# A change to a kernel

A Trainium2 kernel in Tile for eight cores. Each change is traced through the code before it is run; then its result is given, and at the end why.

## The inputs

From the reference program:

~~~python
D_MODEL = 1024
BATCH = 1
SEQ = 256
DEPTH = 2
GRID_W = 64
CTX_LEN = 256
N_MOD = 9
D_FF = 2816
GLA_HEADS = 4
GLA_DK = 64
GLA_DV = 128
GLA_GATE_RANK = 16
GLA_TAU = 16.0
GLA_CHUNK = 64
FOURIER_GROUPS = 4
FOURIER_CH = 128
MLA_HEADS = 8
MLA_NOPE = 64
MLA_ROPE = 32
MLA_V = 64
MLA_Q_RANK = 384
MLA_KV_RANK = 256
ROPE_BASE = 10000.0
Q_BLOCK = 128
N_BRANCH = 3
BRANCH_W = 512
EPS = 1e-6
IN_SPLIT = (
    ('gla_q', GLA_HEADS * GLA_DK),
    ('gla_k', GLA_HEADS * GLA_DK),
    ('gla_v', GLA_HEADS * GLA_DV),
    ('gla_g', GLA_HEADS * GLA_DV),
    ('gla_a_f', GLA_GATE_RANK),
    ('gla_a_b', GLA_GATE_RANK),
    ('fourier', FOURIER_GROUPS * FOURIER_CH),
    ('mla_cq', MLA_Q_RANK),
    ('mla_ckv', MLA_KV_RANK),
    ('mla_kr', MLA_ROPE),
    ('gates', N_BRANCH * D_MODEL),
)
D_IN = sum(s for _, s in IN_SPLIT)
kernel_name = 'hybrid_gla_fnet_mla_macaron'
_drawn_inputs = setup_float32
def setup_float32(seed: int = 0) -> dict:
    key = jax.random.key(0)
    ks = jax.random.split(key, 21)
    L, D = DEPTH, D_MODEL
    def nrm(k, shape, scale=1.0):
        return scale * jax.random.normal(k, shape, jnp.float32)
    return {
        'x': nrm(ks[0], (BATCH, SEQ, D)),
        'c': nrm(ks[1], (BATCH, D)),
        'ctx': nrm(ks[2], (BATCH, CTX_LEN, D)),
        'c_ctx': nrm(ks[3], (D,)),
        'w_mod': nrm(ks[4], (L, D, N_MOD * D), 0.5 * D ** -0.5),
        'b_mod': nrm(ks[5], (L, N_MOD * D), 0.01),
        'norm_pre': 1.0 + nrm(ks[6], (L, 3, D), 0.02),
        'norm_post': 1.0 + nrm(ks[7], (L, 3, D), 0.02),
        'ffn_w_gate': nrm(ks[8], (L, 2, D, D_FF), D ** -0.5),
        'ffn_w_up': nrm(ks[9], (L, 2, D, D_FF), D ** -0.5),
        'ffn_w_down': nrm(ks[10], (L, 2, D_FF, D), D_FF ** -0.5),
        'w_in': nrm(ks[11], (L, D, D_IN), D ** -0.5),
        'gla_w_decay': nrm(ks[12], (L, 2, GLA_GATE_RANK, GLA_HEADS * GLA_DK), GLA_GATE_RANK ** -0.5),
        'gla_b_decay': nrm(ks[13], (L, 2, GLA_HEADS * GLA_DK), 0.01),
        'gla_norm': 1.0 + nrm(ks[14], (L, GLA_DV), 0.02),
        'mla_q_norm': 1.0 + nrm(ks[15], (L, MLA_Q_RANK), 0.02),
        'mla_w_uq': nrm(ks[16], (L, MLA_Q_RANK, MLA_HEADS * (MLA_NOPE + MLA_ROPE)), MLA_Q_RANK ** -0.5),
        'mla_kv_norm': 1.0 + nrm(ks[17], (L, MLA_KV_RANK), 0.02),
        'mla_w_ukv': nrm(ks[18], (L, MLA_KV_RANK, MLA_HEADS * (MLA_NOPE + MLA_V)), MLA_KV_RANK ** -0.5),
        'w_branch': nrm(ks[19], (L, N_BRANCH, BRANCH_W, D), BRANCH_W ** -0.5),
        'w_out': nrm(ks[20], (L, D, D), D ** -0.5),
    }
def setup_float32(seed=0):
    import zlib
    import numpy as np
    out = dict(_drawn_inputs(seed))
    spreads = {}
    factors = {'b_mod': 2.719,
     'norm_pre': 3.586,
     'norm_post': 5.411,
     'gla_b_decay': 8.0,
     'gla_norm': 8.0,
     'mla_q_norm': 8.0,
     'mla_kv_norm': 8.0}
    for name, (base, spread) in spreads.items():
        noise = np.random.default_rng([zlib.crc32(name.encode()), seed]).standard_normal(out[name].shape)
        drawn = base * np.exp(spread * noise) if base else spread * noise
        out[name] = jnp.asarray(drawn.astype(out[name].dtype))
    for name, factor in factors.items():
        out[name] = (out[name] * factor).astype(out[name].dtype)
    return out
def setup_inputs():
    return {k: jnp.asarray(v).astype(jnp.bfloat16) for k, v in setup_float32(0).items()}
~~~

## The kernel

This version passes the check below. Parts that the changes do not touch are left out, as marked.

~~~python
# ... lines 1 to 3 stand in the diff
import concourse.bass as bass
from concourse import mybir
bf = mybir.dt.bfloat16
f32 = mybir.dt.float32
hf = mybir.dt.float16
AF = mybir.ActivationFunctionType
OP = mybir.AluOpType
AX = mybir.AxisListType
G8 = [list(range(8))]
EPS = 1e-6
CTX, LAT = 0, 1
def input_shard_spec():
    ax = ("core_a", "core_b", "hbm")
    return {
# ... lines 18 to 25 left out
        "mla_w_uq": (None, None, ax),
        "mla_w_ukv": (None, None, ax),
# ... lines 28 to 30 left out
def _tables():
    cols = {}
    parts = []
    def add(name, a):
# ... lines 35 to 46 left out
    same = (s // 64) == (t // 64)
# ... lines 48 to 50 left out
    add("maskF", np.tile(same & (so <= to), (1, 2)))
    add("maskB", np.tile(same & (so >= to), (1, 2)))
# ... lines 53 to 59 left out
    rows, colp = n // 64, n % 64
# ... lines 61 to 66 left out
    one = np.ones((64, 256))
# ... lines 68 to 80 left out
    for tt in range(2):
        add(f"Cn{tt}", np.cos(ph)[tt * 128:(tt + 1) * 128] / 16)
    for tt in range(2):
# ... lines 84 to 87 left out
    C, S = np.cos(pc) / math.sqrt(128), np.sin(pc) / math.sqrt(128)
    cc = np.concatenate([C[:, :64], S[:, :64], C[:, 64:], S[:, 64:]], 1).astype(np.float16)
    return cols, const, own, cc
def kernel(tc, ins, outs):
# ... lines 92 to 104 left out
    import contextlib
    with contextlib.ExitStack() as es:
        cp = es.enter_context(tc.sbuf_pool(name="cp", bufs=1))
# ... lines 108 to 110 left out
        def ps(dt=f32):
            return pp.tile([128, 512] if dt == f32 else [128, 1024], dt, name="ps", tag="ps")
        K = cp.tile([128, const_np.shape[1]], hf, name="K")
        def kt(name, r=128):
            a, w = cols[name]
# ... lines 116 to 122 stand in the diff
            nc.vector.tensor_scalar(clamp, src, -40.0, None, OP.max)
# ... lines 124 to 129 stand in the diff
            if after[0] is not None:
                tc.add_manual_dep(i.ins, after[0].ins.name, mybir.DependencyInfo(mybir.DependencyClass.Sync, mybir.DependencyReason.DATA), reason="load pacing")
            return i
        def load_mod(l, j):
            t = wp.tile([128, 3072], bf, name="wm", tag="wm", bufs=3)
            for q2 in range(2):
                ld(t[:, q2 * 1536:(q2 + 1) * 1536], ins["w_mod"][l, :, j * 3072 + q2 * 1536:j * 3072 + (q2 + 1) * 1536])
                yield 1.15
            return t
        def load_gu(l, j):
            g = wp.tile([128, 8, 352], bf, name="wg", tag="wg", bufs=2)
            u = wp.tile([128, 8, 352], bf, name="wu", tag="wu", bufs=2)
            for nm, t in (("ffn_w_gate", g), ("ffn_w_up", u)):
                for q2 in range(2):
                    ld(t[:, 4 * q2:4 * q2 + 4], ins[nm][l, j, 512 * q2:512 * q2 + 512].rearrange("(k p) f -> p k f", p=128))
                    yield 1.08
            return g, u
        def load_d(l, j):
            d = wp.tile([128, 3, 1024], bf, name="wd", tag="wd", bufs=2)
            for i in range(3):
                m = min(128, 352 - 128 * i)
                ld(d[0:m, i], ins["ffn_w_down"][l, j, 128 * i:128 * i + m])
                yield 0.72
            return d
        def load_c(l):
            W = ins["w_in"][l].rearrange("(k p) f -> p k f", p=128)
            wc = wp.tile([128, 8, 736], bf, name="wc", tag="wc", bufs=1)
            for q2 in range(4):
                sl = slice(2 * q2, 2 * q2 + 2)
                ld(wc[:, sl, 0:672], W[:, sl, 2080:2752])
                yield 0.96
            ld(wc[:, :, 704:736], W[:, :, 1536:1568])
# ... lines 162 to 168 left out
            later.append(rot)
            return wc
        wdec = wp.tile([33, 2, 128], bf, name="wdec")
        wuq = wp.tile([128, 6, 128], bf, name="wuq")
        wukv = wp.tile([128, 4, 128], bf, name="wukv")
        ccK = cp.tile([128, 128], hf, name="ccK")
        town = cp.tile([96, 2, 32], hf, name="town")
# ... lines 176 to 183 stand in the diff
            ld(vec2[10:12, 64:128], ins["gla_norm"][:, bass.ds(hq * 64, 64)])
            for dr in range(2):
                ld(wdec[16 * dr:16 * dr + 16, :, 64 * dr:64 * dr + 64], ins["gla_w_decay"][:, dr, :, bass.ds(hd * 64, 64)].rearrange("l r f -> r l f"))
                ld(wdec[32:33, :, 64 * dr:64 * dr + 64], ins["gla_b_decay"][:, dr:dr + 1, bass.ds(hd * 64, 64)].rearrange("l r f -> r l f"))
            ld(ccK[:], cc_d[:, bass.ds(hp * 128, 128)])
            ld(town[:, LAT], own_d[:, bass.ds(pid * 32, 32)])
        def small_ops():
            nc.gpsimd.tensor_copy(town[:, CTX], kt("own0", 96))
            ro = wuq[:, :, 96:128].rearrange("p k (a b c) -> p k a b c", a=2, b=2)
            ri = wuq[:, :, 64:96].rearrange("p k (a b c) -> p k a b c", a=2, b=2)
# ... lines 194 to 197 left out
        def load_z(l):
            W = ins["w_in"][l].rearrange("(k p) f -> p k f", p=128)
            wz = wp.tile([128, 8, 960], bf, name="wz", tag="wz", bufs=1)
            def dup(a, b):
                later.append(lambda: nc.gpsimd.tensor_copy(wz[:, :, a:a + 64], wz[:, :, b:b + 64]))
            ld(wz[:, :, 128:192], W[:, :, bass.ds(hd * 64 + 256, 64)])
            dup(192, 128)
            yield 0.73
            ld(wz[:, :, 256:320], W[:, :, bass.ds(pid * 64 + 512, 64)])
            yield 0.73
            ld(wz[:, :, 320:384], W[:, :, bass.ds(oth + 512, 64)])
            yield 0.73
            ld(wz[:, :, 0:64], W[:, :, bass.ds(hd * 64, 64)])
            dup(64, 0)
            yield 0.73
            ld(wz[:, :, 384:448], W[:, :, bass.ds(pid * 64 + 1024, 64)])
            yield 0.73
            L["z", l] = wz
            ld(wz[:, 0:4, 448:576], W[:, 0:4, bass.ds(hd * 128 + 1568, 128)])
            yield 0.73
            ld(wz[:, 4:8, 448:576], W[:, 4:8, bass.ds(hd * 128 + 1568, 128)])
            yield 0.73
            for b in range(3):
                for q2 in range(2):
                    ld(wz[:, 4 * q2:4 * q2 + 4, 576 + b * 128:704 + b * 128], W[:, 4 * q2:4 * q2 + 4, bass.ds(pid * 128 + 2752 + b * 1024, 128)])
                    yield 0.73
            return wz
        def load_out(l):
            wbac = wp.tile([128, 8, 128], bf, name="wbac", tag="wbac", bufs=1)
            wbb = wp.tile([64, 8, 128], bf, name="wbb", tag="wbb", bufs=1)
            ld(wbb[:], ins["w_branch"][l, 1].rearrange("(r p) f -> p r f", p=64))
            yield 0.73
            ld(wbac[0:64], ins["w_branch"][l, 0].rearrange("(r p) f -> p r f", p=64))
            yield 0.73
            ld(wbac[64:128], ins["w_branch"][l, 2].rearrange("(r p) f -> p r f", p=64))
            yield 0.73
            wo = wp.tile([128, 1024], bf, name="wo", tag="wo", bufs=1)
            ld(wo[:], ins["w_out"][l])
# ... lines 236 to 241 stand in the diff
                ld(K[:, lo:hi], const_d[:, lo:hi])
                yield (hi - lo) * 0.00072
            later.append(small_ops)
            return True
        L = {}
# ... lines 247 to 251 left out
        def enqueue(key, gen, dep=None):
            queue.append([key, gen, dep])
# ... lines 254 to 262 left out
        def finish_later():
            while later:
                f = later.pop(0)
                if f is not None:
# ... lines 267 to 280 left out
        def want(key):
            if key not in L:
                (item,) = [q for q in queue if q[0] == key]
                assert item[2] is None or uses.get(item[2][0], 0) >= item[2][1], key
# ... lines 285 to 296 left out
        cvec = cp.tile([128, 2], bf, name="cvec")
        ld(cvec[:, 0:1], ins["c_ctx"][:].unsqueeze(1))
        nc.scalar.dma_start(out=cvec[:, 1:2], in_=ins["c"][0].unsqueeze(1))
        nc.scalar.preload_act_table_set("natural_log_exp_and_others")
        L["m", 0, 0] = load_now(load_mod(0, 0))
        nident = cols["triF"][0]
        nc.scalar.dma_start(out=K[:, 0:nident], in_=const_d[:, 0:nident])
        vnorm = cp.tile([96, 128], bf, name="vnorm")
        vbias = [cp.tile([72, 128], bf, name=f"vbias{l}") for l in range(2)]
# ... lines 306 to 312 stand in the diff
        next(gu_first)
        next(gu_first)
        ident, half, eight, ones = kt("ident"), kt("half"), kt("eight"), kt("ones")
        identb = cp.tile([128, 128], bf, name="identb")
        nc.vector.tensor_copy(identb[:], ident)
        sgc = cp.tile([128, 4], f32, name="sgc")
        sigmoid(sgc[:, 0:2], sgc[:, 2:4], cvec[:])
        silc = cp.tile([128, 2], hf, name="silc")
        nc.vector.tensor_tensor(silc[:], sgc[:, 0:2], cvec[:], OP.mult)
        channel = {}
        def prepare(stream, token, **dsts):
# ... lines 324 to 326 left out
            for (n, d), sem in zip(dsts.items(), cc.sems):
# ... lines 328 to 330 left out
        def send(stream, n, src, lat=1.0, dur=1.46, **pat):
# ... lines 332 to 339 left out
        vn = cp.tile([128, 96], f32, name="vn")
        vb = [cp.tile([128, 72], f32, name=f"vb{l}") for l in range(2)]
# ... lines 342 to 348 left out
        def modulation(l, j, w):
# ... lines 350 to 352 left out
            ms = ap.tile([128, 48], f32, name="ms", tag="ms", bufs=2)
# ... lines 354 to 358 left out
        def coefficients(l, j, ma):
# ... lines 360 to 367 left out
            post = vn[:, 48 + 24 * l + 8 * j:56 + 24 * l + 8 * j].unsqueeze(2).to_broadcast([128, 8, 2])
# ... lines 369 to 373 left out
        def rsq(srcs, d, n, m=128):
            p = ps()
            for i, a in enumerate(srcs):
                nc.tensor.matmul(p[:, 0:n], lhsT=ones, rhs=a, start=(i == 0), stop=(i == len(srcs) - 1))
            r = ap.tile([128, n], f32, name=f"rs{n}", tag=f"rs{n}", bufs=2)
            nc.scalar.activation(r[0:m], p[0:m, 0:n], AF.Ln, bias=epsb[d][0:m])
            nc.scalar.activation(r[0:m], r[0:m], AF.Exp, scale=-0.5)
            return r
        def bk(r, k):
            return r[:].unsqueeze(1).to_broadcast([128, k, 32])
        X = []
        for s in range(2):
            X.append(cp.tile([128, 8, 32], f32, name=f"X{s}"))
# ... lines 387 to 389 left out
        pv = p[:, 0:512].rearrange("p (k s t) -> p s k t", k=8, s=2)
        for s in range(2):
            nc.vector.tensor_copy(X[s][:], pv[:, s])
        def pre_norm(s, coef):
            A, B, _ = coef(s)
            sq = ap.tile([128, 8, 32], bf, name="sq", tag="sq", bufs=2)
# ... lines 396 to 404 left out
        def prep_h(s):
            prepare(s, f"h{s}", hA=ap.tile([128, 8, 8, 32], hf, name=f"hA{s}", tag=f"hA{s}", bufs=1))
        def prep_mix(s, out):
            d = dict(hA=ap.tile([128, 8, 8, 32], hf, name=f"hA{s}", tag=f"hA{s}", bufs=1),
                     cA=ap.tile([128, 8, 8, 32], hf, name=f"cA{s}", tag=f"cA{s}", bufs=1))
            if out:
                d["bA"] = ap.tile([64, 8, 256], hf, name="bA", tag="bA", bufs=2)
                d["acA"] = ap.tile([128, 8, 256], hf, name="acA", tag="acA", bufs=2)
            prepare(s, f"x{s}", **d)
        def prep_rv(s):
            prepare(s, f"r{s}", rv=ap.tile([128, 8, 8, 32], hf, name=f"rv{s}", tag=f"rv{s}", bufs=1))
        def gather_h(s, h):
            return send(s, "hA", h[:], 1.6, repeat="R p k t -> S p R k t")
        def residual(s, coef, rv, scale_m, prep=None):
            _, _, Gc = coef(s)
            p = ps()
            for r in range(8):
                nc.tensor.matmul(p[:, 0:256], lhsT=scale_m, rhs=rv[:, r].rearrange("p k t -> p (k t)"), start=(r == 0), stop=(r == 7))
            pv = p[:, 0:256].rearrange("p (k t) -> p k t", k=8)
            sq = ap.tile([128, 8, 32], bf, name="sq", tag="sq", bufs=2)
            nc.scalar.activation(sq[:], pv, AF.Square)
            u = ap.tile([128, 8, 32], f32, name="u", tag="u", bufs=2)
            nc.vector.tensor_tensor(u[:], pv, Gc, OP.mult)
            if prep is not None:
                prep()
            yield 0.9, 0.5, False
            r = rsq([sq[:, k] for k in range(8)], 1024, 32)
            nc.vector.tensor_tensor(u[:], u[:], bk(r, 8), OP.mult)
# ... lines 433 to 438 stand in the diff
                    mm = lhs_list(2 * d2 + e)
                    for i, (a, b) in enumerate(mm):
# ... lines 441 to 454 stand in the diff
            acts = []
            def proj(ww, ft, m):
                o = ps()[0:m, 0:256]
                for k in range(8):
                    i = nc.tensor.matmul(o, lhsT=ww[:, k, ft * 128:ft * 128 + m], rhs=hA[:, :, k, :], start=(k == 0), stop=(k == 7))
                    if k == 0:
                        pace(i, 0.85)
# ... lines 462 to 484 stand in the diff
            used(("d", l, j))
            return rv
        def gather_c(l, s, h, wc):
            p = ps()
# ... lines 489 to 491 left out
                    nc.tensor.matmul(p[0:m, t * 32:t * 32 + 32], lhsT=wc[:, k, t * 128:t * 128 + m], rhs=h[:, k, :], start=(k == 0), stop=(k == 7))
            pv = p[:, 0:192].rearrange("p (t n) -> p t n", t=6)
            t5 = ap.tile([97, 32], hf, name="t5", tag="t5", bufs=2)
            nc.gpsimd.memset(t5[96:97, :], 1.0)
# ... lines 496 to 513 stand in the diff
            for k in range(8):
                i = nc.tensor.matmul(p[0:m, 0:256], lhsT=wz[:, k, c:c + m], rhs=hA[:, :, k, :], start=(k == 0), stop=(k == 7))
                if k == 0 and z_pace:
                    pace(i, z_pace)
            return p
        nrmv = [cp.tile([128, 6], f32, name=f"nrmv{l}") for l in range(2)]
        def vectors2():
            p = ps(bf)
# ... lines 522 to 529 stand in the diff
            kT = ap.tile([128, 256], hf, name=f"kT{s}", tag=f"kT{s}", bufs=1)
            p = ps()
            for t in range(2):
                nc.tensor.matmul(p[0:64, 0:256], lhsT=wukv[:, t, 0:64], rhs=cA[:, :, 3 + t, :], start=(t == 0), stop=(t == 1))
            nc.scalar.copy(kT[0:64, :], p[0:64, 0:256])
            nc.gpsimd.tensor_copy(kT[64:128, :].rearrange("p (r t) -> p r t", r=8), cA[64:128, :, 5, :])
            cK = ap.tile([128, 2, 256], hf, name="cK", tag="cK", bufs=1)
            nc.vector.tensor_copy(cK[:].rearrange("p k (r t) -> p k r t", r=8), cA[:, :, 3:5, :].rearrange("p r k t -> p k r t"))
            vS = ap.tile([128, 2, 64], hf, name=f"vS{s}", tag=f"vS{s}", bufs=1)
            p = ps()
            for tt in range(2):
                for t in range(2):
                    nc.tensor.matmul(p[:, tt * 64:tt * 64 + 64], lhsT=cK[:, t, tt * 128:(tt + 1) * 128], rhs=wukv[:, t, 64:128], start=(t == 0), stop=(t == 1))
            nc.scalar.copy(vS[:], p[:, 0:128].rearrange("p (a b) -> p a b", a=2))
            return kT, vS
        def mla(l, s, cA, wuq, kvs, dst):
            p = ps()
            for t in range(3):
                nc.tensor.matmul(p[:, 0:256], lhsT=wuq[:, t, :], rhs=cA[:, :, t, :], start=(t == 0), stop=(t == 2))
            qT = ap.tile([128, 256], hf, name="qT", tag="qT", bufs=1)
            nc.vector.tensor_tensor(qT[:], p[:, 0:256], kt(f"T{s}"), OP.mult)
            yield 0.33, 0.5, False
            nk = len(kvs) * 256
# ... lines 553 to 558 stand in the diff
                    nc.tensor.matmul(p[:, i * 256:(i + 1) * 256], lhsT=qT[:, qt * 128:(qt + 1) * 128], rhs=kT[:], start=True, stop=True)
# ... lines 560 to 571 stand in the diff
                    nc.tensor.transpose(p[:, t * 128:(t + 1) * 128], P[:, t * 128:(t + 1) * 128], ident)
                nc.vector.tensor_copy(pT[:, 0:nk // 128, qt * 128:(qt + 1) * 128], p[:, 0:nk].rearrange("p (a b) -> p a b", b=128))
                yield 0.06 * nk // 128, (0.6 if qt else 0.0), False
            p = ps()
            for t in range(nk // 128):
                nc.tensor.matmul(p[64:128, 0:256], lhsT=kvs[t // 2][1][:, t % 2, :], rhs=pT[:, t, :], start=(t == 0), stop=(t == nk // 128 - 1))
            nc.scalar.copy(dst[64:128, :], p[64:128, 0:256])
        def fourier(s, hA, wz):
            p = ztile(hA, wz, 448)
            xT = ap.tile([128, 256], hf, name="xT", tag="xT", bufs=1)
            nc.scalar.copy(xT[:], p[:, 0:256])
            yield 1.1, 0.6, False
            p = ps()
            for tt in range(2):
                nc.tensor.matmul(p[:, tt * 128:(tt + 1) * 128], lhsT=xT[:, tt * 128:(tt + 1) * 128], rhs=ccK[:], start=True, stop=True)
            a = ap.tile([128, 2, 128], hf, name="fa", tag="fa", bufs=1)
            nc.scalar.copy(a[:], p[:, 0:256].rearrange("p (a b) -> p a b", a=2))
            yield 0.12, 0.6, False
            p = ps()
            i = 0
            for tt in range(2):
                for c, nm in ((0, "Cn"), (64, "Sn")):
                    nc.tensor.matmul(p[0:64, 0:256], lhsT=a[:, tt, c:c + 64], rhs=kt(f"{nm}{tt}"), start=(i == 0), stop=(i == 3))
                    i += 1
            yb = ap.tile([64, 256], hf, name="yb", tag="yb", bufs=2)
            nc.scalar.copy(yb[:], p[0:64, 0:256])
# ... lines 598 to 628 stand in the diff
            p = ps()
            for tt in range(2):
                lg = nc.tensor.matmul(p[:, tt * 128:(tt + 1) * 128], lhsT=aT[:, tt * 128:(tt + 1) * 128], rhs=wdec, start=True, stop=True)
            e = ap.tile([128, 256], f32, name="ge", tag="ge", bufs=1)
            nc.scalar.activation(e[:], p[:, 0:256], AF.Abs)
            nc.scalar.activation(e[:], e[:], AF.Exp, scale=-1.0)
            nc.scalar.activation(e[:], e[:], AF.Ln, bias=1.0)
            la = ap.tile([128, 2, 128], bf, name="la", tag="la", bufs=2)
            nc.vector.scalar_tensor_tensor(la[:].rearrange("p a b -> p (a b)"), p[:, 0:256], 0.0, e[:], OP.min, OP.subtract)
            return la, lg
        def gla_state(s, la, kS, qS, v, st, want_out):
            pE = ps()
            for tt in range(2):
                nc.tensor.matmul(pE[0:64, tt * 128:(tt + 1) * 128], lhsT=la[:, tt, 0:64], rhs=kt("triF"), start=True, stop=True)
                nc.tensor.matmul(pE[64:128, tt * 128:(tt + 1) * 128], lhsT=la[:, tt, 64:128], rhs=kt("triB"), start=True, stop=True)
            for tt in range(2):
                nc.tensor.matmul(pE[0:64, 256:261], lhsT=la[:, tt, 0:64], rhs=kt(f"pairF{tt}"), start=(tt == 0), stop=(tt == 1))
            for tt in range(2):
                nc.tensor.matmul(pE[64:128, 256:261], lhsT=la[:, tt, 64:128], rhs=kt(f"pairB{tt}"), start=(tt == 0), stop=(tt == 1))
            E = ap.tile([128, 256], f32, name="E", tag="E", bufs=1)
            nc.vector.tensor_scalar(E[:], pE[:, 0:256], 40.0, -40.0, OP.min, OP.max)
            gg = ap.tile([128, 6], f32, name="gg", tag=f"gg{s}", bufs=1)
            nc.scalar.activation(gg[:, 0:5], pE[:, 256:261], AF.Exp)
            en = ap.tile([128, 256], f32, name="en", tag="en", bufs=1)
            nc.scalar.activation(en[:], E[:], AF.Exp, scale=-1.0)
            kk = ap.tile([128, 256], bf, name="kk", tag="kk", bufs=2)
            nc.vector.tensor_tensor(kk[:], kS[:], en[:], OP.mult)
            qq = None
            if want_out:
                ep = ap.tile([128, 256], f32, name="ep", tag="ep", bufs=1)
                nc.scalar.activation(ep[:], E[:], AF.Exp)
                qq = ap.tile([128, 256], bf, name="qq", tag="qq", bufs=2)
                nc.vector.scalar_tensor_tensor(qq[:], qS[:], 0.125, ep[:], OP.mult, OP.mult)
            yield 0.5, 1.7, False
            pt = ps(bf)
            for tt in range(2):
                nc.tensor.transpose(pt[:, tt * 128:(tt + 1) * 128], kk[:, tt * 128:(tt + 1) * 128], identb[:])
            kt_ = ap.tile([128, 2, 128], bf, name="ktok", tag="ktok", bufs=2)
            nc.scalar.copy(kt_[:], pt[:, 0:256].rearrange("p (a b) -> p a b", a=2))
            at = []
            if want_out:
                for dr, nm in ((0, "maskF"), (1, "maskB")):
                    pa = ps()
                    rows = slice(64 * dr, 64 * dr + 64)
                    for tt in range(2):
                        cs = slice(tt * 128, (tt + 1) * 128)
                        nc.tensor.matmul(pa[:, cs], lhsT=kk[rows, cs], rhs=qq[rows, cs], start=True, stop=True)
                    a = ap.tile([128, 256], bf, name="att", tag="att", bufs=4)
                    nc.vector.tensor_tensor(a[:], pa[:, 0:256], kt(nm), OP.mult)
# ... lines 678 to 722 stand in the diff
            nc.vector.scalar_tensor_tensor(to[:], po[0:64, 0:256], nrmv[l][0:64, 5:6], tg[:], OP.mult, OP.mult)
            yield 0.4, 0.5, False
            r = rsq([sq[:]], 128, 256, 64)
# ... lines 726 to 743 stand in the diff
                        a, x = wbac[0:64, r, :], acA[0:64, r, :]
                    elif b == 1:
                        a, x = wbb[:, r, :], bA[:, r, :]
                    else:
                        a, x = wbac[64:128, r, :], acA[64:128, r, :]
                    nc.tensor.matmul(pb[:, 0:256], lhsT=a, rhs=x, start=(r == 0), stop=(r == 7))
                t = ap.tile([128, 256], hf, name="mt", tag="mt", bufs=2)
                nc.vector.tensor_tensor(t[:], tg[:], pb[:, 0:256], OP.mult)
                yield 1.1, (0.9 if b == 2 else 0), False
                if m is not None:
                    o = ap.tile([128, 256], hf, name=f"mo{b}", tag=f"mo{b}", bufs=1)
                    nc.vector.tensor_tensor(o[:], m[:], t[:], OP.add)
# ... lines 756 to 758 left out
            return (yield from scatter_y(s, lambda dt: [(wo[:, dt * 128:(dt + 1) * 128], m[:])]))
        coefs = {}
        shared = {}
        def start():
            vectors(0)
            ma, cpy = modulation(0, 0, L["m", 0, 0])
# ... lines 765 to 771 stand in the diff
            (("d", 0, 0), load_d, None), (("m", 0, 1), load_mod, None), (("const", 0), load_const, None), (("c", 0), load_c, None),
            (("z", 0), load_z, None), (("out", 0), load_out, None),
            (("m", 0, 2), load_mod, None), (("gu", 0, 1), load_gu, None), (("d", 0, 1), load_d, None),
            (("m", 1, 0), load_mod, None), (("gu", 1, 0), load_gu, (("gu", 0, 0), 2)), (("d", 1, 0), load_d, (("d", 0, 0), 2)),
# ... lines 776 to 794 left out
        def prep_out():
            shared["xall"] = wp.tile([32, 8, 1024], bf, name="xall", tag="wz", bufs=1)
            prepare(LAT, "m", xall=shared["xall"])
        def stream(s):
            prep_h(s)
            h = yield from pre_norm(s, coefs[0, 0])
            hA = gather_h(s, h)
            yield 0.2, 0, True
            yield 0, until(s, "hA"), True
            for l in range(2):
# ... lines 805 to 814 left out
                cA = yield from gather_c(l, s, h, want(("c", l)))
                used(("c", l))
                yield 0.2, 0, True
                yield 0, until(s, "hA"), True
                out = (s == LAT) or not last
                if ("z", l) not in L:
                    want(("z", l))
                wz = L["z", l]
                kS, qS, v, tg = yield from gla_z(s, hN, wz, out)
# ... lines 824 to 826 left out
                if out:
                    wz = want(("z", l))
                    bA = yield from fourier(s, hN, wz)
                kvs = rope_keys(l, s, cA, wukv[:, 2 * l:2 * l + 2])
                shared["kv", l, s] = kvs
                yield 0.7, 0.5, False
                st = None
                if s == LAT:
                    yield from need(("st", l))
                    st = shared["st", l]
                st, qq, at, sb = yield from gla_state(s, la, kS, qS, v, st, out)
                if s == CTX:
                    shared["st", l] = st
                if not out:
                    return
# ... lines 842 to 848 stand in the diff
                used(("z", l))
                c2 = coef_of(l, 2, s)
                wout = want(("out", l))
                yield 0, until(s, "acA"), False
                rv = yield from merge(s, gts, acA, bA, *wout)
                used(("out", l))
                yield 0, until(s, "rv"), False
                yield from residual(s, coefs[l, 1], rv, ident, lambda: prep_h(s))
                yield 0.22, 1.7, False
                h = yield from pre_norm(s, c2)
                hA = gather_h(s, h)
                yield 0.22, 0, True
                yield 0, until(s, "hA"), True
                rv = yield from ffn(l, 1, s, hA)
# ... lines 863 to 865 left out
                yield from residual(s, coefs[l, 2], rv, eight, prep_out if last else lambda: prep_h(s))
                if not last:
                    yield 0.22, 1.7, False
                    h = yield from pre_norm(s, c0)
                    hA = gather_h(s, h)
                    yield 0.22, 0, True
                    yield 0, until(s, "hA"), True
# ... lines 873 to 878 stand in the diff
        while any(live):
            cand = [i for i in range(2) if live[i] and not blocked[i]]
            now = [i for i in cand if ready[i] <= clk[0]]
            i = min(now, key=lambda i: (bulk[i], i)) if now else min(cand, key=lambda i: ready[i])
# ... lines 883 to 885 left out
            except StopIteration:
                live[i] = False
                blocked = [False, False]
                continue
            if r is None:
                blocked[i] = True
                continue
# ... lines 893 to 896 left out
        xo = cp.tile([128, 8, 32], bf, name="xo")
        nc.vector.tensor_copy(xo[:], X[LAT][:])
        po = ps(bf)
        for k in range(8):
            nc.tensor.transpose(po[0:32, k * 128:(k + 1) * 128], xo[:, k, :], identb[:])
        xt = cp.tile([32, 1024], bf, name="xt")
        nc.vector.tensor_copy(xt[:], po[0:32, :])
        send(LAT, "xall", xt[:], repeat="R p d -> S p R d")
        ov = out_ap.rearrange("(r t) d -> t r d", r=8)
        nc.sync.dma_start(out=ov[:, 0:4], in_=xall[:, 0:4])
        nc.scalar.dma_start(out=ov[:, 4:8], in_=xall[:, 4:8])
~~~

## The check

Each version is built for the chip and then run in the instruction-level simulator with its race detector on. The run must end, and the outputs must be finite and agree with the reference within bounds. A version can fail by a data race, a semaphore race, a deadlock, NaN or inf, wrong values, a read of memory that it has not written, or a refusal by the build. The simulator fills memory that was never written with NaN and refuses most reads of bytes that still belong to an earlier tile. Tile gives a tile its slot at its first write; tiles of one tag take their slots in the order in which the code first writes them, while other ready work may be reordered; a deadlock over slots is found when the kernel is built.

## Change 1, to the kernel above

~~~diff
--- before.py
+++ after.py
@@ -1,3 +1,4 @@
+import functools
 import math
 import numpy as np
 import ml_dtypes
@@ -116,7 +117,7 @@
             return K[0:r, a:a + w]
         epst = cp.tile([128, 4], f32, name="epst")
         epsb = {}
-        for i, d in enumerate((1024, 384, 256, 128)):
+        for i, d in enumerate((1024, 768, 128)):
             nc.gpsimd.memset(epst[:, i:i + 1], d * EPS)
             epsb[d] = epst[:, i:i + 1]
         def sigmoid(t, clamp, src):
@@ -124,6 +125,10 @@
             nc.scalar.activation(clamp, clamp, AF.Exp, scale=-1.0)
             nc.scalar.activation(clamp, clamp, AF.Ln, bias=1.0)
             nc.scalar.activation(t, clamp, AF.Exp, scale=-1.0)
+        twos = cp.tile([128, 128], bf, name="twos")
+        threes = cp.tile([128, 128], bf, name="threes")
+        nc.gpsimd.memset(twos[:], 2.0)
+        nc.gpsimd.memset(threes[:], 3.0)
         after = [None]
         def ld(out, in_):
             i = nc.sync.dma_start(out=out, in_=in_)
@@ -176,8 +181,6 @@
         vec2 = cp.tile([14, 128], bf, name="vec2")
         def load_small():
             nc.gpsimd.memset(wdec[:], 0.0)
-            ld(wuq[:, :, 0:96], ins["mla_w_uq"].rearrange("l (k p) f -> p (l k) f", p=128))
-            ld(wukv[:], ins["mla_w_ukv"].rearrange("l (k p) f -> p (l k) f", p=128))
             ld(vec2[0:6], ins["mla_q_norm"].rearrange("l (a b) -> (l a) b", b=128))
             ld(vec2[6:10], ins["mla_kv_norm"].rearrange("l (a b) -> (l a) b", b=128))
             ld(vec2[10:12, 0:64], ins["gla_norm"][:, bass.ds(hp * 64, 64)])
@@ -236,6 +239,10 @@
             yield 0.73
             return wbac, wbb, wo
         def load_const(l):
+            ld(wuq[:, :, 0:96], ins["mla_w_uq"].rearrange("l (k p) f -> p (l k) f", p=128))
+            yield 0.82
+            ld(wukv[:], ins["mla_w_ukv"].rearrange("l (k p) f -> p (l k) f", p=128))
+            yield 0.73
             w = const_np.shape[1]
             for lo in range(nident, w, 1024):
                 hi = min(w, lo + 1024)
@@ -306,7 +313,7 @@
         nc.scalar.dma_start(out=vnorm[0:48], in_=ins["norm_pre"].rearrange("l j (a b) -> (l j a) b", b=128))
         nc.scalar.dma_start(out=vnorm[48:96], in_=ins["norm_post"].rearrange("l j (a b) -> (l j a) b", b=128))
         nc.scalar.dma_start(out=vbias[0][:], in_=ins["b_mod"][0].rearrange("(a b) -> a b", b=128))
-        xin = cp.tile([64, 1024], bf, name="xin")
+        xin = ap.tile([64, 1024], bf, name="xin", tag="ys", bufs=2)
         ld(xin[0:32, :], ins["ctx"][0])
         ld(xin[32:64, :], ins["x"][0])
         gu_first = load_gu(0, 0)
@@ -433,6 +440,12 @@
             nc.vector.tensor_tensor(X[s][:], X[s][:], u[:], OP.add)
         def scatter_y(s, lhs_list):
             ys = ap.tile([128, 8, 8, 32], hf, name="ys", tag="ys", bufs=2)
+            def evacuate(p, d2):
+                pv = p[:].rearrange("p (k s t) -> p k s t", k=2, s=8)
+                ov = ys[:, :, 2 * d2:2 * d2 + 2, :].rearrange("p s k t -> p k s t")
+                nc.vector.tensor_copy(ov[:, 0], pv[:, 0])
+                nc.scalar.copy(ov[:, 1], pv[:, 1])
+            prev = None
             for d2 in range(4):
                 p = ps()
                 for e in range(2):
@@ -441,14 +454,11 @@
                         q = nc.tensor.matmul(p[:, e * 256:(e + 1) * 256], lhsT=a, rhs=b, start=(i == 0), stop=(i == len(mm) - 1))
                         if e == 0 and i == 0 and d2 < 2 and len(mm) > 1:
                             pace(q, 0.65)
-                pv = p[:].rearrange("p (k s t) -> p k s t", k=2, s=8)
-                ov = ys[:, :, 2 * d2:2 * d2 + 2, :].rearrange("p s k t -> p k s t")
-                for e in range(2):
-                    if e == 0:
-                        nc.vector.tensor_copy(ov[:, e], pv[:, e])
-                    else:
-                        nc.scalar.copy(ov[:, e], pv[:, e])
+                if prev is not None:
+                    prev()
+                prev = functools.partial(evacuate, p, d2)
                 yield 0.27 * len(mm), 0, True
+            prev()
             return send(s, "rv", ys[:], 0.9, rearrange="R p S k t -> S p R k t")
         def ffn(l, j, s, hA):
             wg, wu = want(("gu", l, j))
@@ -462,23 +472,30 @@
                 return o
             ms = (128, 128, 96)
             sg = []
-            for ft in range(3):
+            prev = None
+            def silu(ft, g):
                 m = ms[ft]
-                g = proj(wg, ft, m)
                 c = ap.tile([128, 256], f32, name="th", tag="th", bufs=2)
-                t = ap.tile([128, 256], hf, name="sg", tag="sg", bufs=3)
+                t = ap.tile([128, 256], hf, name="sg", tag="sg", bufs=4)
                 sigmoid(t[0:m], c[0:m], g)
                 nc.vector.scalar_tensor_tensor(t[0:m], t[0:m], 1.0 / 16, g, OP.mult, OP.mult)
                 sg.append(t)
-                yield 1.1, 0, True
-            prep_rv(s)
-            for ft in range(3):
+            def act(ft, u):
                 m = ms[ft]
-                u = proj(wu, ft, m)
                 a = ap.tile([128, 256], hf, name="act", tag="act", bufs=6)
                 nc.vector.tensor_tensor(a[0:m], sg[ft][0:m], u, OP.mult)
                 acts.append((a, m))
-                yield 1.1, (0.5 if ft == 2 else 0), True
+            for ww, post in ((wg, silu), (wu, act)):
+                if ww is wu:
+                    prep_rv(s)
+                for ft in range(3):
+                    o = proj(ww, ft, ms[ft])
+                    if prev is not None:
+                        prev()
+                    prev = functools.partial(post, ft, o)
+                    yield 1.1, 0, True
+            prev()
+            yield 0, 0.4, True
             used(("gu", l, j))
             wd = want(("d", l, j))
             rv = yield from scatter_y(s, lambda dt: [(wd[0:m, i, dt * 128:(dt + 1) * 128], a[0:m]) for i, (a, m) in enumerate(acts)])
@@ -496,18 +513,23 @@
             nc.vector.tensor_tensor(t5[0:96, :], pv[0:96, 5, :], town[:, s], OP.mult)
             sq = ap.tile([128, 5, 32], bf, name="sqc", tag="sqc", bufs=2)
             nc.scalar.activation(sq[:], pv[:, 0:5], AF.Square)
+            u = ap.tile([128, 5, 32], f32, name="uc", tag="uc", bufs=2)
+            nc.vector.tensor_tensor(u[:], pv[:, 0:5], nrmv[l][:, 0:5].unsqueeze(2).to_broadcast([128, 5, 32]), OP.mult)
             yield 1.4, 0.5, False
             p2 = ps()
             nc.tensor.matmul(p2[:, 0:32], lhsT=kt("M", 97), rhs=t5[:], start=True, stop=True)
             pay = ap.tile([128, 8, 32], hf, name="pay", tag="pay", bufs=2)
             nc.gpsimd.memset(pay[:, 6:8, :], 0.0)
             nc.vector.tensor_copy(pay[:, 5, :], p2[:, 0:32])
-            for lo, hi, d in ((0, 3, 384), (3, 5, 256)):
-                r = rsq([sq[:, t] for t in range(lo, hi)], d, 32)
-                nv = nrmv[l][:, lo:hi].unsqueeze(2).to_broadcast([128, hi - lo, 32])
-                u = ap.tile([128, 5, 32], f32, name="uc", tag="uc", bufs=2)
-                nc.vector.tensor_tensor(u[:, lo:hi], pv[:, lo:hi], nv, OP.mult)
-                nc.vector.tensor_tensor(pay[:, lo:hi], u[:, lo:hi], bk(r, hi - lo), OP.mult)
+            pr = ps()
+            for o, ww, lo, hi in ((0, twos, 0, 3), (32, threes, 3, 5)):
+                for t in range(lo, hi):
+                    nc.tensor.matmul(pr[:, o:o + 32], lhsT=ww[:], rhs=sq[:, t], start=(t == lo), stop=(t == hi - 1))
+            rc = ap.tile([128, 2, 32], f32, name="rc", tag="rc", bufs=2)
+            nc.scalar.activation(rc[:], pr[:, 0:64].rearrange("p (a b) -> p a b", a=2), AF.Ln, bias=epsb[768])
+            nc.scalar.activation(rc[:], rc[:], AF.Exp, scale=-0.5)
+            for i, (lo, hi) in enumerate(((0, 3), (3, 5))):
+                nc.vector.tensor_tensor(pay[:, lo:hi], u[:, lo:hi], rc[:, i].unsqueeze(1).to_broadcast([128, hi - lo, 32]), OP.mult)
             return send(s, "cA", pay[:], 2.2, repeat="R p k t -> S p R k t")
         def ztile(hA, wz, c, m=128, z_pace=0.85):
             p = ps()
@@ -522,8 +544,8 @@
             nc.tensor.transpose(p[:, 0:12], vec2[0:12], identb[0:12, 0:12])
             for l in range(2):
                 t = nrmv[l]
-                nc.vector.tensor_scalar(t[:, 0:3], p[:, 3 * l:3 * l + 3], math.sqrt(384.0), None, OP.mult)
-                nc.vector.tensor_scalar(t[:, 3:5], p[:, 6 + 2 * l:8 + 2 * l], 16.0, None, OP.mult)
+                nc.vector.tensor_scalar(t[:, 0:3], p[:, 3 * l:3 * l + 3], math.sqrt(768.0), None, OP.mult)
+                nc.vector.tensor_scalar(t[:, 3:5], p[:, 6 + 2 * l:8 + 2 * l], math.sqrt(768.0), None, OP.mult)
                 nc.vector.tensor_scalar(t[:, 5:6], p[:, 10 + l:11 + l], math.sqrt(128.0), None, OP.mult)
             vectors(1)
         def rope_keys(l, s, cA, wukv):
@@ -553,6 +575,7 @@
             scale = 96 ** -0.5
             pT = ap.tile([128, 4, 256], hf, name="pT", tag="pT", bufs=1)
             Ps = []
+            mxs = []
             for qt in range(2):
                 p = ps()
                 for i, (kT, _) in enumerate(kvs):
@@ -560,12 +583,15 @@
                 mx = ap.tile([128, 4], f32, name="mx", tag="mx", bufs=4)
                 nc.vector.reduce_max(mx[:, 0:1], p[:, 0:nk], axis=AX.X)
                 nc.vector.tensor_scalar(mx[:, 1:2], mx[:, 0:1], -scale, None, OP.mult)
+                mxs.append((p, mx))
+            for p, mx in mxs:
                 P = ap.tile([128, 512], hf, name="P", tag="P", bufs=2)
                 nc.scalar.activation(P[:, 0:nk], p[:, 0:nk], AF.Exp, bias=mx[:, 1:2], scale=scale, accum_out=mx[:, 2:3])
+                Ps.append(P)
+            for P, (p, mx) in zip(Ps, mxs):
                 nc.vector.reciprocal(mx[:, 3:4], mx[:, 2:3])
                 nc.vector.tensor_scalar(P[:, 0:nk], P[:, 0:nk], mx[:, 3:4], None, OP.mult)
-                Ps.append(P)
-            yield 0.11 * nk // 128, 1.5, False
+            yield 0.13 * nk // 128, (1.5 if nk == 256 else 2.3), False
             for qt, P in enumerate(Ps):
                 p = ps(hf)
                 for t in range(nk // 128):
@@ -598,31 +624,38 @@
             return send(s, "bA", yb[:], 0.8, 0.73, repeat="R p f -> S p R f")
         def gla_z(s, hA, wz, want_out):
             kS = ap.tile([128, 256], hf, name="kS", tag="kS", bufs=2)
-            nc.scalar.copy(kS[:], ztile(hA, wz, 128)[:, 0:256])
+            p = ztile(hA, wz, 128)
             yield 1.1, 0, True
+            qS = tg = None
             if want_out:
                 qS = ap.tile([128, 256], hf, name="qS", tag="qS", bufs=2)
-                nc.vector.tensor_copy(qS[:], ztile(hA, wz, 0)[:, 0:256])
+                p1 = ztile(hA, wz, 0)
+                nc.scalar.copy(kS[:], p[:, 0:256])
                 yield 1.1, 0, True
             pvt = ztile(hA, wz, 256)
+            if want_out:
+                nc.vector.tensor_copy(qS[:], p1[:, 0:256])
+            else:
+                nc.scalar.copy(kS[:], p[:, 0:256])
+            yield 1.1, 0, True
             vT = ap.tile([128, 256], hf, name="vT", tag="vT", bufs=1)
-            nc.scalar.copy(vT[:], pvt[:, 0:256])
-            yield 1.1, 0, True
-            tg = None
             if want_out:
                 pg = ztile(hA, wz, 384, 64)
+                nc.scalar.copy(vT[:], pvt[:, 0:256])
+                yield 1.1, 0, True
                 tg = ap.tile([64, 256], hf, name="tg", tag="tg", bufs=2)
                 tq = ap.tile([64, 256], f32, name="tq", tag="tq", bufs=1)
                 sigmoid(tg[:], tq[:], pg[0:64, 0:256])
                 nc.vector.tensor_tensor(tg[:], tg[:], pg[0:64, 0:256], OP.mult)
-                yield 1.1, 0, True
+            else:
+                nc.scalar.copy(vT[:], pvt[:, 0:256])
             pv = ps(hf)
             for tt in range(2):
                 nc.tensor.transpose(pv[:, tt * 128:(tt + 1) * 128], vT[:, tt * 128:(tt + 1) * 128], ident)
             v = ap.tile([128, 2, 128], hf, name="v", tag="v", bufs=2)
             nc.vector.tensor_copy(v[:], pv[:, 0:256].rearrange("p (a b) -> p a b", a=2))
             yield 0.12, 0, True
-            return kS, (qS if want_out else None), v, tg
+            return kS, qS, v, tg
         def gla_la(s, cA, wdec):
             aT = ap.tile([33, 256], hf, name="aT", tag="aT", bufs=1)
             nc.gpsimd.tensor_copy(aT[:].rearrange("p (r t) -> p r t", r=8), cA[0:33, :, 5, :])
@@ -678,45 +711,37 @@
                     at.append(a)
             yield 0.35, 0.5, False
             pS = [ps(), ps()]
-            for c in range(4):
-                tt, par = c // 2, c % 2
-                rows = slice(64 * par, 64 * par + 64)
-                nc.tensor.matmul(pS[par][0:64, tt * 128:(tt + 1) * 128], lhsT=kt_[rows, tt, 0:64], rhs=v[rows, tt, :], start=True, stop=True)
-                nc.tensor.matmul(pS[par][64:128, tt * 128:(tt + 1) * 128], lhsT=kt_[rows, tt, 64:128], rhs=v[rows, tt, :], start=True, stop=True)
+            for i in range(4):
+                for dr, c in ((0, i), (1, 3 - i)):
+                    rows = slice(64 * (c % 2), 64 * (c % 2) + 64)
+                    nc.tensor.matmul(pS[i % 2][64 * dr:64 * dr + 64, (i // 2) * 128:(i // 2 + 1) * 128], lhsT=kt_[rows, c // 2, 64 * dr:64 * dr + 64], rhs=v[rows, c // 2, :], start=True, stop=True)
             U = ap.tile([128, 4, 128], f32, name="U", tag=f"U{s}", bufs=1)
             sb = ap.tile([128, 4, 128], bf, name="sb", tag="sb", bufs=1)
-            if st is None:
-                nc.gpsimd.memset(sb[0:64, 0, :], 0.0)
-                nc.gpsimd.memset(sb[64:128, 3, :], 0.0)
-            else:
+            if st is not None:
                 Uc, gc = st
                 cr = ap.tile([128, 1], f32, name="cr", tag="cr", bufs=2)
                 nc.vector.tensor_tensor(cr[:], gc[:, 4:5], gg[:, 0:1], OP.mult)
             for i in range(4):
-                for dr in range(2):
-                    c = i if dr == 0 else 3 - i
-                    rows = slice(64 * dr, 64 * dr + 64)
-                    Sc = pS[c % 2][rows, (c // 2) * 128:(c // 2 + 1) * 128]
-                    if i == 0 and st is None:
-                        nc.vector.tensor_copy(U[rows, 0, :], Sc)
-                        continue
-                    if i == 0:
-                        prev, g = Uc[rows, 3, :], cr[rows, 0:1]
-                    else:
-                        prev, g = U[rows, i - 1, :], gg[rows, i:i + 1]
-                    if want_out:
-                        nc.scalar.activation(sb[rows, c, :], prev, AF.Copy, scale=g)
-                    nc.vector.scalar_tensor_tensor(U[rows, i, :], prev, g, Sc, OP.mult, OP.add)
-            yield 0.5, 2.6, False
+                Sc = pS[i % 2][:, (i // 2) * 128:(i // 2 + 1) * 128]
+                if i == 0 and st is None:
+                    nc.vector.tensor_copy(U[:, 0, :], Sc)
+                    continue
+                prev, g = (Uc[:, 3, :], cr[:, 0:1]) if i == 0 else (U[:, i - 1, :], gg[:, i:i + 1])
+                if want_out:
+                    nc.scalar.activation(sb[:, i, :], prev, AF.Copy, scale=g)
+                nc.vector.scalar_tensor_tensor(U[:, i, :], prev, g, Sc, OP.mult, OP.add)
+            yield 0.5, 1.6, False
             return (U, gg), qq, at, sb
-        def gla_out(l, s, v, qq, at, sb, tg, dst):
+        def gla_out(l, s, v, qq, at, sb, carried, tg, dst):
             po = ps()
             for tt in range(2):
                 cs = slice(tt * 128, (tt + 1) * 128)
                 nc.tensor.matmul(po[:, cs], lhsT=v[:, tt, :], rhs=at[0][:, cs], start=True, stop=False)
                 nc.tensor.matmul(po[:, cs], lhsT=v[:, tt, :], rhs=at[1][:, cs], start=False, stop=False)
                 for c in (2 * tt, 2 * tt + 1):
-                    nc.tensor.matmul(po[:, c * 64:c * 64 + 64], lhsT=sb[:, c, :], rhs=qq[:, c * 64:c * 64 + 64], start=False, stop=(c % 2 == 1))
+                    mm = [(rows, i) for rows, i in ((slice(0, 64), c), (slice(64, 128), 3 - c)) if i or carried]
+                    for n, (rows, i) in enumerate(mm):
+                        nc.tensor.matmul(po[:, c * 64:c * 64 + 64], lhsT=sb[rows, i, :], rhs=qq[rows, c * 64:c * 64 + 64], start=False, stop=(c % 2 == 1 and n == len(mm) - 1))
             sq = ap.tile([128, 256], bf, name="sqo", tag="sqo", bufs=1)
             nc.scalar.activation(sq[:], po[:, 0:256], AF.Square)
             to = ap.tile([64, 256], f32, name="to", tag="to", bufs=1)
@@ -726,18 +751,23 @@
             nc.vector.tensor_tensor(dst[0:64, :], to[:], r[0:64, :], OP.mult)
         def gates(hA, wz):
             r = []
-            for b in range(3):
-                pg = ztile(hA, wz, 576 + b * 128)
+            def sig(p):
                 c = ap.tile([128, 256], f32, name="th", tag="th", bufs=2)
-                tg = ap.tile([128, 256], hf, name="tgt", tag="tgt", bufs=3)
-                sigmoid(tg[:], c[:], pg[:, 0:256])
+                tg = ap.tile([128, 256], hf, name="tgt", tag="tgt", bufs=4)
+                sigmoid(tg[:], c[:], p[:, 0:256])
                 r.append(tg)
+            prev = None
+            for b in (1, 0, 2):
+                p = ztile(hA, wz, 576 + b * 128)
+                if prev is not None:
+                    sig(prev)
+                prev = p
                 yield 1.1, 0, True
+            sig(prev)
             return r
         def merge(s, gts, acA, bA, wbac, wbb, wo):
             m = None
-            for b in (1, 0, 2):
-                tg = gts[b]
+            for b, tg in zip((1, 0, 2), gts):
                 pb = ps()
                 for r in range(8):
                     if b == 0:
@@ -765,7 +795,6 @@
             after[0] = cpy
             L["gu", 0, 0] = load_now(gu_first)
             ld(vbias[1][:], ins["b_mod"][1].rearrange("(a b) -> a b", b=128))
-            load_small()
             used(("m", 0, 0))
             coefs[0, 0] = coefficients(0, 0, ma)
         for key, fn, dep in (
@@ -842,7 +871,7 @@
                 ac = ap.tile([128, 256], hf, name="ac", tag="ac", bufs=2)
                 prep_rv(s)
                 yield from mla(l, s, cA, wuq[:, 3 * l:3 * l + 3], [kvs] if s == CTX else [kvs, shared["kv", l, CTX]], ac)
-                yield from gla_out(l, s, v, qq, at, sb, tg, ac)
+                yield from gla_out(l, s, v, qq, at, sb, s == LAT, tg, ac)
                 acA = send(s, "acA", ac[:], 1.6, repeat="R p f -> S p R f")
                 yield 0.1, 0, True
                 gts = yield from gates(hN, wz)
@@ -873,6 +902,7 @@
         es.enter_context(tc.manual_schedule())
         start()
         gens = [stream(CTX), stream(LAT)]
+        load_small()
         ready, bulk, live = [0.0, 0.0], [False, False], [True, True]
         blocked = [False, False]
         clk[:] = [0.0, 0.0]
~~~

### Trace

1. The diff, in order.
 - Import of `functools`.
 - `epsb` keys become 1024, 768, 128.
 - New constants `twos` and `threes`, [128,128] bf16, set by gpsimd memsets.
 - The `wuq` and `wukv` loads move from `load_small` to `load_const`.
 - `xin` moves from pool `cp` to pool `ap`, tag `ys`.
 - `scatter_y` evacuates one PSUM tile late.
 - `ffn` does the same through `silu` and `act`; tag `sg` goes from 3 to 4 slots.
 - `gather_c` moves `u` before the yield and forms both norms in one bank `pr`, with new tag `rc`.
 - `vectors2` scales by sqrt(768).
 - `mla` splits the softmax into three loops.
 - `gla_z` delays its evacuations.
 - `gla_state` re-indexes `pS` and `sb` by step i and drops two memsets.
 - `gla_out` takes `carried` and splits the state matmul into two K=64 halves.
 - `gates` runs in order 1, 0, 2 with `tgt` at 4 slots, and `merge` zips that order.
 - `load_small` runs after `start()`.

2. Norm constants. Does any printed `rsq` call still ask for 384 or 256? The printed calls use 1024 and 128; line 396 onward of `pre_norm` is left out. The q sum becomes 2·Σ + 768·eps, and its weight takes sqrt(768), which equals the old sqrt(384)/sqrt(Σ + 384·eps). For kv, 3·256 = 768, so the identity holds too. In `pr`, columns 0:32 take t=0..2 and finish before `start` at t=3 opens columns 32:64. That start clears written-bits over the bank but not data, and group one needs no further add. `rc[:, i]` is [128,32], broadcast to 3 or 2. The values agree.

3. Moved loads. `wuq` is read by `small_ops`, and `later.append(small_ops)` stands at the end of `load_const`, after both `ld` lines. `mla` and `rope_keys` run after the `M` table has been used, which also comes from the constants. `town[:, LAT]`, `wdec` and `vec2` are written in `load_small()`, which is traced before the `while any(live)` loop advances either generator. The call site of `vectors2` is left out; if it is inside a generator or `later`, its reads follow.

4. `xin` under tag `ys`. It needs 2048 bytes in a 4096-byte slot and is the first tile of the tag. Its readers, at lines 387 to 389, are left out but must precede the copies to `X`. The first `ys` takes the second slot and the next one waits for `xin`. The order is acyclic. Space: `xin` gives back 2048 bytes; `twos` and `threes` add 512, `sg` 512, `tgt` 512, `rc` 512. The net is zero.

5. Deferred evacuations. In `ffn` the calls of `prev` run silu0 after gate projection 1, silu1 after gate 2, silu2 after up projection 0, act0 after up 1, act1 after up 2, and act2 after the loop. `functools.partial` binds `ft` and `o` at once, so no late binding occurs. `sg` has three entries before act0 reads `sg[0]`. In `scatter_y`, d2=0 is copied after the d2=1 matmuls, d2=3 by the final `prev()`, and then `send` follows. Each stream holds one PSUM tile across a yield and two briefly.
 Could `sg` run out if LAT stops mid-way and CTX enters `ffn`? LAT holding two or more of four slots would block CTX's three. Whether the streams meet there depends on times in left-out lines, so this stays possible and unproved.

6. `gla_z`, `gates`, `mla`. With output, `kS` is copied after the second projection, `qS` after the third, and `vT` after the fourth. Without output, `kS` is copied after the v projection and `vT` just before the transpose. In `gates` the list is built as branches 1, 0, 2 and zipped with `(1, 0, 2)`. `mla` has two P tiles over two slots and two `mx` over four; each reciprocal follows its own `accum_out`. These agree with the old dataflow.

7. `gla_state` values. For i=0 the forward half uses chunk 0 and the backward half chunk 3, both into `pS[0]` columns 0:128. For i=2 they are chunks 2 and 1, into `pS[0]` columns 128:256. For i=3 they are chunks 3 and 0, into `pS[1]` columns 128:256. The reader takes `pS[i % 2]` at `(i // 2) * 128`, the same place. `sb[:, i]` holds the state before step i. With `st` None, slot i=0 is never written, and `if i or carried` skips it because CTX passes False. No unwritten read arises.

8. `gla_state` row tiles. K is 64, so the operand rows select row tile 0 or 64. In `pS[0]` the lower partitions receive chunks 0 and 2, both at rows 0:64; the upper partitions receive chunks 3 and 1, both at rows 64:128. In `pS[1]` the rows are reversed, again one row tile per half. No bank and quadrant mixes row tiles. One bank does receive both row tiles, where the old code kept `pS[par]` per row tile. The Trainium skill's PSUM page quotes the vendor that different row tiles may not access one bank at the same time, while its own measurement names bank × quadrant. This place is doubtful.

9. `gla_out` row tiles. The old matmul took `lhsT=sb[:, c, :]`, K=128, the whole array height. The new loop issues `lhsT=sb[rows, i, :], rhs=qq[rows, ...]` for rows 0:64 and then 64:128.
 - LAT, c=0: rows 0:64 with i=0, then rows 64:128 with i=3, both into `po[:, 0:64]`.
 - CTX, c=0: only rows 64:128, i=3.
 - CTX, c=1: rows 0:64, i=1, then rows 64:128, i=2, both into `po[:, 64:128]`.
 - c=3, CTX: only rows 0:64, i=3, with `stop` on it.
 Each output spans all 128 partitions, so both halves of a pair write the same bank, quadrants and columns.

10. Does anything order the two halves? They are adjacent on TensorE with no wait between them. The Trainium skill's page on the tensor engine says that matmuls in different row groups run concurrently, with starts about 4 ns apart, and end in program order. The PSUM page measures two TensorE writes from different row tiles of one tiling mode into one bank × quadrant as a collision, or wrong sums, and leaves the synchronisation to software. Tile gives two TensorE instructions queue order only, which does not cover row tiles. Finishing order does not stop overlap: 64 columns stream from both halves at once.

11. Do the other half-height matmuls avoid this? The two `pa` tiles are one per direction. `merge` uses rows 0:64 for branch 0 and 64:128 for branch 2, each with its own `pb`. Only the new `gla_out` mixes row tiles inside a single accumulation.

12. Weighing. The arithmetic holds and no unwritten bytes are reached. Slot exhaustion in `sg` is possible only under unseen timing. The row-tile pair into `po` occurs on every run, first in CTX at layer 0, c=1, with `pS` a weaker earlier suspect of the same kind. The forecast is a PSUM bank conflict between unordered TensorE writes. The remaining doubt is whether the race detector models row-tile concurrency.

Verdict before the run: it fails with a data race (chance of passing: 27 in 100).

### Result

The version failed with a data race.

~~~text
concourse.bass_interp.WorkerRaceCondition: Worker process crashed during simulation: 1 (exit code 1), 3 (exit code 1), 4 (exit code 1), 5 (exit code 1), 6 (exit code 1), 7 (exit code 1), 8 (exit code 1)
Worker 1 raised bass_rust.PsumBankConflict: PSUM bank conflict (core 0): PE WRITE(ps_1172) and the earlier PE WRITE(ps_1172) both use PSUM bank 5, partitions 0-31, and nothing orders them: the earlier instruction is PE instruction #1024 and engine PE is only synchronized with PE instructions through #1014. PSUM collision: two Tensor Engine matmuls from different row tiles (stationary operands at SBUF partitions 64 and 0, tiling mode 64x128) write the same PSUM bank quadrant (partitions 0-127 and 0-127) without ordering. The PE array runs different row tiles of one tiling mode concurrently; on  [cut]
Prior Instruction I-1175 :  PE Matmult out=[dt.float32@ps_1172_set:[[512, 128], [1, 64]]] in=[dt.bfloat16@qq_993_set+16384:[[256, 64], [1, 64]], dt.bfloat16@sb_1075_set+33152:[[512, 64], [1, 128]]] start_tensor_calc=False stop_tensor_calc=False tile_size=(64, 128) tile_position=(64, 0) ldweights=False  layer=timed_kernel
Current Instruction I-1176 :  PE Matmult out=[dt.float32@ps_1172_set+64:[[512, 128], [1, 64]]] in=[dt.bfloat16@qq_993_set+64:[[256, 64], [1, 64]], dt.bfloat16@sb_1075_set+128:[[512, 64], [1, 128]]] start_tensor_calc=False stop_tensor_calc=False tile_size=(64, 128) tile_position=(0, 0) ldweights=False  layer=timed_kernel
Prior Instruction Traceback:
File "kernel.py", line 915, in kernel
r = next(gens[i])
File "kernel.py", line 874, in stream
yield from gla_out(l, s, v, qq, at, sb, s == LAT, tg, ac)
File "kernel.py", line 744, in gla_out
nc.tensor.matmul(po[:, c * 64:c * 64 + 64], lhsT=sb[rows, i, :], rhs=qq[rows, c * 64:c * 64 + 64], start=False, stop=(c % 
~~~

## Trying a fix

Steps 9 and 10 found it. In `ps_1172`, I-1175 (`sb` +33152, position (64, 0)) is c=0, i=3 of CTX; I-1176 (`sb` +128, position (0, 0)) is c=1, i=1. So c=0 and c=1 collide before c=1's pair. Chunk-ordered `sb` restores K=128.

~~~diff
--- before.py
+++ after.py
@@ -718,5 +718,8 @@
             U = ap.tile([128, 4, 128], f32, name="U", tag=f"U{s}", bufs=1)
             sb = ap.tile([128, 4, 128], bf, name="sb", tag="sb", bufs=1)
-            if st is not None:
+            if st is None:
+                nc.gpsimd.memset(sb[0:64, 0, :], 0.0)
+                nc.gpsimd.memset(sb[64:128, 3, :], 0.0)
+            else:
                 Uc, gc = st
                 cr = ap.tile([128, 1], f32, name="cr", tag="cr", bufs=2)
@@ -729,9 +732,10 @@
                 prev, g = (Uc[:, 3, :], cr[:, 0:1]) if i == 0 else (U[:, i - 1, :], gg[:, i:i + 1])
                 if want_out:
-                    nc.scalar.activation(sb[:, i, :], prev, AF.Copy, scale=g)
+                    nc.scalar.activation(sb[0:64, i, :], prev[0:64], AF.Copy, scale=g[0:64])
+                    nc.scalar.activation(sb[64:128, 3 - i, :], prev[64:128], AF.Copy, scale=g[64:128])
                 nc.vector.scalar_tensor_tensor(U[:, i, :], prev, g, Sc, OP.mult, OP.add)
             yield 0.5, 1.6, False
             return (U, gg), qq, at, sb
-        def gla_out(l, s, v, qq, at, sb, carried, tg, dst):
+        def gla_out(l, s, v, qq, at, sb, tg, dst):
             po = ps()
             for tt in range(2):
@@ -740,7 +744,5 @@
                 nc.tensor.matmul(po[:, cs], lhsT=v[:, tt, :], rhs=at[1][:, cs], start=False, stop=False)
                 for c in (2 * tt, 2 * tt + 1):
-                    mm = [(rows, i) for rows, i in ((slice(0, 64), c), (slice(64, 128), 3 - c)) if i or carried]
-                    for n, (rows, i) in enumerate(mm):
-                        nc.tensor.matmul(po[:, c * 64:c * 64 + 64], lhsT=sb[rows, i, :], rhs=qq[rows, c * 64:c * 64 + 64], start=False, stop=(c % 2 == 1 and n == len(mm) - 1))
+                    nc.tensor.matmul(po[:, c * 64:c * 64 + 64], lhsT=sb[:, c, :], rhs=qq[:, c * 64:c * 64 + 64], start=False, stop=(c % 2 == 1))
             sq = ap.tile([128, 256], bf, name="sqo", tag="sqo", bufs=1)
             nc.scalar.activation(sq[:], po[:, 0:256], AF.Square)
@@ -872,5 +874,5 @@
                 prep_rv(s)
                 yield from mla(l, s, cA, wuq[:, 3 * l:3 * l + 3], [kvs] if s == CTX else [kvs, shared["kv", l, CTX]], ac)
-                yield from gla_out(l, s, v, qq, at, sb, s == LAT, tg, ac)
+                yield from gla_out(l, s, v, qq, at, sb, tg, ac)
                 acA = send(s, "acA", ac[:], 1.6, repeat="R p f -> S p R f")
                 yield 0.1, 0, True
~~~

Every matmul into `po` now spans K=128, so no two row tiles meet there. The lower half of `sb` gets chunks 0 to 3 and the upper half 3 to 0; the two memsets fill what CTX skips. No tile or byte is added, and the full-width `U` chain and the `pS` layout stay. The `pS` writes came before the failing pair without a report, which favours them. Later code that the stop hid, in `gates`, `merge` and LAT, remains the main risk. Chance of passing: 85 in 100.

The patched version passed the check.

The run confirms that the pair writing `po` was the fault and that the later code passes; the patched version was not run on a chip. The patch cures it: every matmul into `po` is full height. It gives up the split state matmul, the step-indexed `sb` with its one full-width `activation` per step, and the dropped memsets. The check reported no other place; the `pS` layout, which still puts both row tiles into one bank though never into one quadrant, was accepted by the simulator only.

## Why change 1 failed

The deciding rule stands in the message and on the Trainium skill's PSUM page: different row tiles of one tiling mode run concurrently, and queue order does not keep their writes to one bank and quadrant apart. Before the change, `lhsT=sb[:, c, :]` protected these lines: its operand was full height, so no second row tile wrote `po`.

The fault is not the simulator's alone: the PSUM page measures error 1004 on trn2 for such writes at 4 or more fp32 columns, and here there are 64. This kernel on a chip: not run.

The trace in hindsight. The forecast was right, by the right cause: steps 9 and 10 decided it.

Step 12 is false in "first in CTX at layer 0, c=1": the reported pair is c=0's only state matmul and c=1's first, in different columns.

The doubt about the detector is settled: it models row tiles. The `pS` layout that step 8 suspected remains in the patched version and was accepted there; each quadrant of a bank sees one row tile, which fits the measured bank × quadrant rule. The `sg` allocation that step 5 doubted is in the patched version too and did not stop it; its timing lay in left-out lines. Step 3 rested partly on left-out lines.

To carry over. When matmuls of one tiling mode take operands from different row tiles, as the halves of a split K=128 matmul do, check every two from different row tiles that write the same PSUM bank and quadrant with nothing but queue order between them, adjacent or not and across different columns too: TensorE queue order does not separate different row tiles.
